# A change to a kernel

A Trainium2 kernel in Tile. Each change is traced through the code before it is run; then its result is given, and at the end why.

## The reference

~~~python
import jax, jax.numpy as jnp
from jax import lax
import numpy as np
D_MODEL = 1024
BATCH = 1
SEQ = 1024
DEPTH = 1
D_MIX = D_MODEL
D_POOL = D_MIX // 2
D_LRU = D_MIX - D_POOL
POOL_WINDOWS = (2, 4, 8, 16)
N_POOL_GROUPS = len(POOL_WINDOWS)
POOL_GROUP_WIDTH = D_POOL // N_POOL_GROUPS
LRU_HEADS = 8
LRU_BLOCK = D_LRU // LRU_HEADS
CONV_WIDTH = 4
LRU_C = 8.0
D_FF = 4 * D_MODEL
PLE_DIM = 256
RMS_EPS = 1e-6
D_IN_PROJ = D_POOL + D_LRU + D_LRU
kernel_name = "hybrid_pool_rglru_block"
def rms_norm(x, g):
    xf = x.astype(jnp.float32)
    y = xf * lax.rsqrt(jnp.mean(xf * xf, axis=-1, keepdims=True) + RMS_EPS)
    return (y * g.astype(jnp.float32)).astype(x.dtype)
def multiscale_pool_mixer(u, pool_w, pool_b, pool_scale):
    B, S, _ = u.shape
    ug = u.reshape(B, S, N_POOL_GROUPS, POOL_GROUP_WIDTH).astype(jnp.float32)
    csum = jnp.cumsum(ug, axis=1)
    t = jnp.arange(S)
    outs = []
    for g, w in enumerate(POOL_WINDOWS):
        c = csum[:, :, g]
        c_lag = jnp.pad(c, ((0, 0), (w, 0), (0, 0)))[:, :S]
        count = jnp.minimum(t + 1, w).astype(jnp.float32)
        outs.append((c - c_lag) / count[None, :, None] - ug[:, :, g])
    d = jnp.stack(outs, axis=2).astype(u.dtype)
    y = jnp.einsum('bsgc,gcd->bsgd', d, pool_w) + pool_b
    return y.reshape(B, S, D_POOL) * pool_scale
def causal_depthwise_conv(u, w, b):
    S = u.shape[1]
    upad = jnp.pad(u, ((0, 0), (CONV_WIDTH - 1, 0), (0, 0)))
    y = b
    for k in range(CONV_WIDTH):
        y = y + upad[:, k:k + S] * w[k]
    return y
def _linear_recurrence_combine(c1, c2):
    a1, b1 = c1
    a2, b2 = c2
    return a1 * a2, a2 * b1 + b2
def rg_lru(u, gate_a_w, gate_a_b, gate_x_w, gate_x_b, lru_L):
    B, S, W = u.shape
    uh = u.reshape(B, S, LRU_HEADS, LRU_BLOCK)
    r = jax.nn.sigmoid(jnp.einsum('bshi,hij->bshj', uh, gate_a_w) + gate_a_b).reshape(B, S, W)
    i = jax.nn.sigmoid(jnp.einsum('bshi,hij->bshj', uh, gate_x_w) + gate_x_b).reshape(B, S, W)
    log_a = LRU_C * r.astype(jnp.float32) * jax.nn.log_sigmoid(lru_L.astype(jnp.float32))
    a = jnp.exp(log_a)
    mult = jnp.sqrt(-jnp.expm1(2.0 * log_a))
    is_first = (jnp.arange(S) == 0)[None, :, None]
    mult = jnp.where(is_first, 1.0, mult)
    b = mult * (i * u).astype(jnp.float32)
    _, h = lax.associative_scan(_linear_recurrence_combine, (a, b), axis=1)
    return h.astype(u.dtype)
def setup_inputs(seed: int = 0) -> dict:
    key = jax.random.key(seed)
    ks = jax.random.split(key, 24)
    f32 = jnp.float32
    nrm = lambda k, shape, scale: jax.random.normal(k, shape, f32) * scale
    gain = lambda k, shape: 1.0 + 0.05 * jax.random.normal(k, shape, f32)
    L = DEPTH
    rad = jnp.sqrt(jax.random.uniform(ks[12], (L, D_LRU), f32, 0.9 ** 2, 0.999 ** 2))
    lru_L = jnp.log(rad) - jnp.log1p(-rad)
    return {
        "x": jax.random.normal(ks[0], (BATCH, SEQ, D_MODEL), f32),
        "p": jax.random.normal(ks[1], (DEPTH, BATCH, SEQ, PLE_DIM), f32),
        "norm_mix_g": gain(ks[2], (L, D_MODEL)),
        "w_in": nrm(ks[3], (L, D_MODEL, D_IN_PROJ), D_MODEL ** -0.5),
        "pool_w": nrm(ks[4], (L, N_POOL_GROUPS, POOL_GROUP_WIDTH, POOL_GROUP_WIDTH), POOL_GROUP_WIDTH ** -0.5),
        "pool_b": nrm(ks[5], (L, N_POOL_GROUPS, POOL_GROUP_WIDTH), 0.01),
        "pool_scale": gain(ks[6], (L, D_POOL)),
        "conv_w": nrm(ks[7], (L, CONV_WIDTH, D_LRU), CONV_WIDTH ** -0.5),
        "conv_b": nrm(ks[8], (L, D_LRU), 0.01),
        "gate_a_w": nrm(ks[9], (L, LRU_HEADS, LRU_BLOCK, LRU_BLOCK), LRU_BLOCK ** -0.5),
        "gate_a_b": nrm(ks[10], (L, LRU_HEADS, LRU_BLOCK), 0.01),
        "gate_x_w": nrm(ks[11], (L, LRU_HEADS, LRU_BLOCK, LRU_BLOCK), LRU_BLOCK ** -0.5),
        "gate_x_b": nrm(ks[13], (L, LRU_HEADS, LRU_BLOCK), 0.01),
        "lru_L": lru_L,
        "w_out": nrm(ks[14], (L, D_MIX, D_MODEL), D_MIX ** -0.5),
        "norm_mlp_g": gain(ks[15], (L, D_MODEL)),
        "w_up": nrm(ks[16], (L, D_MODEL, D_FF), D_MODEL ** -0.5),
        "w_down": nrm(ks[17], (L, D_FF, D_MODEL), D_FF ** -0.5),
        "norm_ple_g": gain(ks[18], (L, D_MODEL)),
        "w_ple_gate": nrm(ks[19], (L, D_MODEL, D_MODEL), D_MODEL ** -0.5),
        "b_ple_gate": nrm(ks[20], (L, D_MODEL), 0.01),
        "w_ple_proj": nrm(ks[21], (L, PLE_DIM, D_MODEL), PLE_DIM ** -0.5),
        "norm_final_g": gain(ks[22], (D_MODEL,)),
    }
def reference(x, p, norm_mix_g, w_in, pool_w, pool_b, pool_scale, conv_w, conv_b,
              gate_a_w, gate_a_b, gate_x_w, gate_x_b, lru_L, w_out, norm_mlp_g,
              w_up, w_down, norm_ple_g, w_ple_gate, b_ple_gate, w_ple_proj, norm_final_g):
    h = x
    for l in range(DEPTH):
        z = rms_norm(h, norm_mix_g[l])
        proj = z @ w_in[l]
        u_pool = proj[..., :D_POOL]
        u_lru = proj[..., D_POOL:D_POOL + D_LRU]
        u_gate = proj[..., D_POOL + D_LRU:]
        y_pool = multiscale_pool_mixer(u_pool, pool_w[l], pool_b[l], pool_scale[l])
        xb = causal_depthwise_conv(u_lru, conv_w[l], conv_b[l])
        y_lru = rg_lru(xb, gate_a_w[l], gate_a_b[l], gate_x_w[l], gate_x_b[l], lru_L[l])
        y_lru = y_lru * jax.nn.gelu(u_gate)
        h = h + jnp.concatenate([y_pool, y_lru], axis=-1) @ w_out[l]
        z = rms_norm(h, norm_mlp_g[l])
        h = h + jnp.square(jax.nn.relu(z @ w_up[l])) @ w_down[l]
        z = rms_norm(h, norm_ple_g[l])
        gate = jax.nn.sigmoid(z @ w_ple_gate[l] + b_ple_gate[l])
        h = h + gate * (p[l] @ w_ple_proj[l])
    return rms_norm(h, norm_final_g)
_drawn_inputs = setup_inputs
def setup_inputs(seed=0):
    import zlib
    import numpy as np
    out = dict(_drawn_inputs(seed))
    spreads = {}
    factors = {'pool_b': 8.0,
     'conv_b': 6.399,
     'gate_a_b': 64.0,
     'gate_x_b': 64.0,
     'norm_ple_g': 23.814,
     'b_ple_gate': 200.0}
    for name, (base, spread) in spreads.items():
        noise = np.random.default_rng([zlib.crc32(name.encode()), seed]).standard_normal(out[name].shape)
        drawn = base * np.exp(spread * noise) if base else spread * noise
        out[name] = __import__('jax').numpy.asarray(drawn.astype(out[name].dtype))
    for name, factor in factors.items():
        out[name] = (out[name] * factor).astype(out[name].dtype)
    return out
~~~

## The kernel

This version passes the check below.

~~~python
from contextlib import ExitStack
import concourse.bass as bass
import concourse.tile as tile
from concourse import mybir
from concourse._compat import with_exitstack
F32 = mybir.dt.float32
F32R = mybir.dt.float32r
AF = mybir.ActivationFunctionType
ALU = mybir.AluOpType
P = 128
S = 1024
D = 1024
DFF = 4096
HALF = 512
EPS = 1e-6
WARM = 17
LATER = ((), (0, 1), (2, 3), (4, 5), (6, 7), (), ())
LAST_POOL = (3, 6)
GROUPS = (slice(0, 512), slice(512, 768), slice(768, 1024))
NT = D // P
ORDER = ((0, 1, 2, 3, 4, 5, 6, 7), (2, 3, 4, 5, 6, 7, 0, 1), (0, 1, 4, 5, 6, 7, 2, 3))
FETCH = ((0, 1, 2, 3), (0, 1), (2, 3))
NLRU = 4
NPOOL = 4
WINDOWS = (2, 4, 8, 16)
TAPS = 4
CHUNK = 8
NCHUNK = DFF // P // CHUNK
NPAIR = DFF // P // 2
PLE = 256
COLS = {}
_n = 0
for _name, _w in (
    ("g_mix", 8), ("g_mlp", 8), ("g_ple", 8), ("g_fin", 8), ("pool_b", 4), ("pool_s", 4),
    ("conv_w", 16), ("conv_b", 4), ("ga_b", 4), ("gx_b", 4), ("lru_l", 4), ("b_ple", 8),
):
    COLS[_name] = _n
    _n += _w
NVEC = _n
@with_exitstack
def block_kernel(
    ctx: ExitStack,
    tc: tile.TileContext,
    xT: bass.AP,
    pT: bass.AP,
    vec: bass.AP,
    w_lru: bass.AP,
    w_in: bass.AP,
    pool_w: bass.AP,
    gates: bass.AP,
    w_out: bass.AP,
    w_up: bass.AP,
    w_down: bass.AP,
    w_gate: bass.AP,
    w_proj: bass.AP,
    outT: bass.AP,
):
    nc = tc.nc
    pool = ctx.enter_context(tc.tile_pool(name="pool", bufs=1))
    wp = ctx.enter_context(tc.tile_pool(name="wp", bufs=2))
    pp = ctx.enter_context(tc.tile_pool(name="pp", bufs=2, space=bass.MemoryType.PSUM))
    pd = ctx.enter_context(tc.tile_pool(name="pd", bufs=4, space=bass.MemoryType.PSUM))
    def fixed(name, dt):
        return pool.tile([P, S], dt, name=name)
    h_all = pool.tile([P, NT, S], F32, name="h")
    H = [h_all[:, i] for i in range(NT)]
    T = [fixed(f"t{i}", F32) for i in range(6)]
    A = [(fixed(f"ah{i}", F32R), fixed(f"al{i}", F32R)) for i in range(NT)]
    spaces = {}
    def space(name, n, dt):
        spaces[name] = ExitStack()
        sb = spaces[name].enter_context(tc.tile_pool(name=name, bufs=1))
        return [sb.tile([P, S], dt, name=f"{name}{i}") for i in range(n)]
    def leave(name):
        spaces.pop(name).close()
    def pairs(tiles):
        return list(zip(tiles[::2], tiles[1::2]))
    R = fixed("rstd", F32)
    HL = pool.tile([P, 4, HALF], F32R, name="hl")
    dram = ctx.enter_context(tc.tile_pool(name="act", bufs=1, space=bass.MemoryType.DRAM))
    ACT = [
        [[dram.tile([P, S], F32, name=f"act{c}_{ij}_{tp}") for tp in range(2)] for ij in range(4)]
        for c in range(NCHUNK)
    ]
    B = pairs(space("y", 12, F32R)) + pairs(space("y2", 4, F32R))
    def bank(name):
        return pd.tile([P, HALF], F32, tag="pd", name=name)
    def banks(name):
        return pp.tile([P, S], F32, tag="pp", name=name)
    HALVES = FIRST, SECOND = slice(0, HALF), slice(HALF, S)
    turn = []
    def psum(name, one=False):
        turn.append(name)
        if one or len(turn) % 2 == 1:
            return [(slice(0, S), banks(name))]
        return [(hs, bank(f"{name}_{hs.start}")) for hs in HALVES]
    def f32(ap):
        return ap.bitcast(F32)
    def col(name, i):
        c = COLS[name] + i
        return vecs[:, c : c + 1]
    def split(src, hi, lo, g=None, eng=None):
        if g is None:
            nc.scalar.activation(hi, src, AF.Copy)
            (eng or nc.vector).tensor_tensor(lo, src, f32(hi), ALU.subtract)
        else:
            nc.scalar.activation(hi, src, AF.Identity, scale=g)
            nc.vector.scalar_tensor_tensor(lo, src, g, f32(hi), ALU.mult, ALU.subtract)
    def raw_tile(name):
        return wp.tile([P, S], F32, tag="raw", name=f"{name}_raw")
    def weight_tiles(name):
        return [wp.tile([P, S], F32R, tag=f"w{x}", name=f"{name}_{x}") for x in ("hi", "lo")]
    def load_weights(src, name, width=S, eng=None):
        raw = raw_tile(name)[:, :width]
        hi, lo = (t[:, :width] for t in weight_tiles(name))
        nc.sync.dma_start(raw, src)
        split(raw, hi, lo, eng=eng)
        return hi, lo
    def split_weights(name, *srcs):
        hi, lo = weight_tiles(name)
        n = 0
        for src in srcs:
            w = src.shape[-1]
            split(src, hi[:, n : n + w], lo[:, n : n + w])
            n += w
        return [(hi[:, hs], lo[:, hs]) for hs in HALVES]
    def dv(op, to, x, y):
        nc.vector.tensor_tensor(to, x, y, op)
    def gp(op, to, x, y):
        nc.gpsimd.tensor_tensor(to, x, y, op)
    up_raw, up_spare = {}, []
    def load_up(m):
        if m >= NPAIR:
            return
        up_raw[m] = [raw_tile(f"wu{m}_{i}") for i in range(2)] if m % 2 == 0 else up_spare[:2]
        for i, hs in enumerate((slice(0, S), slice(S, 2 * S))):
            nc.sync.dma_start(up_raw[m][i], w_up[m][:, hs])
    def up_blocks(m):
        a, b = up_raw[m]
        return a, b, a[:, FIRST], a[:, SECOND], b[:, FIRST], b[:, SECOND]
    def up_step(m, step):
        name = f"wu{m}_{step}"
        if m == 0:
            if step == 0:
                load_up(0)
            a, b, a11, a12, a21, a22 = up_blocks(0)
            s1, s2 = (R[:, hs] for hs in HALVES)
            if step == 0:
                gp(ALU.add, s1, a21, a22)
                gp(ALU.subtract, s2, s1, a11)
                gp(ALU.subtract, a21, a11, a21)
                return split_weights(name, s2, a21)
            if step == 1:
                w = split_weights(name, a22, s1)
                load_up(1)
                return w
            if step == 2:
                w = split_weights(name, a)
                gp(ALU.subtract, a12, a12, s2)
                return w
            return split_weights(name, a12)
        a, b, a11, a12, a21, a22 = up_blocks(m)
        s1 = T[5][:, HALVES[m % 2]]
        if step == 0:
            w = split_weights(name, a)
            gp(ALU.add, s1, a21, a22)
            gp(ALU.subtract, a21, a11, a21)
            return w
        if step == 1:
            gp(ALU.subtract, a11, s1, a11)
            gp(ALU.subtract, a12, a12, a11)
            w = split_weights(name, a)
            load_up(m + 1)
            return w
        return split_weights(name, b if step == 2 else s1)
    W, X = {}, {}
    TYPES = ("P1", "P2", "P6", "P7", "P4", "P5", "P3")
    def load_w(c, ij):
        if c < NCHUNK:
            for qp in range(2):
                load_w_part(c, ij, qp)
    def load_w_part(c, ij, qp):
        if c < NCHUNK:
            nc.sync.dma_start(W[ij, qp], w_down[c, ij, qp])
    def load_x_part(c, ij, tp):
        if c < NCHUNK:
            nc.sync.dma_start(X[ij, tp], ACT[c][ij][tp])
    def down_step(c, kind, qp):
        name = f"wd{c}_{kind}_{qp}"
        w11, w12, w21, w22 = (W[ij, qp] for ij in range(4))
        s1 = T[4 + qp]
        if kind == "P1":
            return split_weights(name, w11)
        if kind == "P2":
            w = split_weights(name, w12)
            gp(ALU.add, s1, w21, w22)
            gp(ALU.subtract, w21, w11, w21)
            gp(ALU.subtract, w11, s1, w11)
            gp(ALU.subtract, w12, w12, w11)
            return w
        src, ij = {"P6": (w11, 0), "P7": (w21, 2), "P4": (w22, 3), "P5": (s1, None), "P3": (w12, 1)}[kind]
        w = split_weights(name, src)
        if ij is not None:
            load_w_part(c + 1, ij, qp)
        return w
    todo = [(load_weights, w_lru[k * P : (k + 1) * P, :], f"wl{k}", 3 * P) for k in range(NT)]
    todo += [(load_weights, w_in[i], f"wi{i}", S, nc.gpsimd if i < 3 else None) for i in range(9)]
    todo += [(load_weights, w_out[o], f"wo{o}") for o in range(NT)]
    todo += [(up_step, m, step) for m in range(NPAIR) for step in range(4)]
    todo += [
        (down_step, c, kind, qp) for c in range(NCHUNK) for kind in TYPES for qp in range(2)
    ]
    for g, os in enumerate(FETCH):
        todo += [
            (load_weights, w_gate[o], f"wg{g}_{o}", S, nc.gpsimd if g else None) for o in os
        ]
    todo.reverse()
    asked = []
    def ask():
        if todo:
            fn, *args = todo.pop()
            asked.append(fn(*args))
    def weights():
        ask()
        return asked.pop(0)
    def small_weights(name, raw):
        hi, lo = HL[:, 2], HL[:, 3]
        split(raw, hi, lo)
        return hi, lo
    def mm(parts, whi, wlo, zhi, zlo, first, last):
        outs = [
            (slice(hs.start + n, hs.start + min(n + HALF, w)), ps[:, n : min(n + HALF, w)])
            for hs, ps in parts
            for w in (hs.stop - hs.start,)
            for n in range(0, w, HALF)
        ]
        for w, z in ((whi, zhi), (whi, zlo), (wlo, zhi)):
            for hs, ps in outs:
                nc.tensor.matmul(
                    ps, w, z[:, hs],
                    start=first and z is zhi and w is whi,
                    stop=last and w is wlo,
                )
    def kblk(t, k):
        return t[:, k * P : (k + 1) * P]
    vecs = pool.tile([P, NVEC], F32, name="vecs")
    nc.scalar.dma_start(vecs, vec)
    ones_f = pool.tile([P, P], F32, name="ones_f")
    nc.gpsimd.memset(ones_f, 1.0)
    ones = pool.tile([P, P], F32R, name="ones")
    nc.vector.tensor_copy(ones, ones_f)
    eps = pool.tile([P, 1], F32, name="eps")
    nc.scalar.activation(eps, ones_f[:, :1], AF.Copy, scale=EPS)
    recip_t = pool.tile([P, 16], F32, name="recip_t")
    for i in range(16):
        nc.gpsimd.memset(recip_t[:, i : i + 1], float(i + 1))
    nc.vector.reciprocal(recip_t, recip_t)
    class Norm:
        def __init__(self, name, acc, tmp, eng=None):
            self.name, self.acc, self.tmp = name, acc, tmp
            self.eng = eng or nc.vector
            self.n = {}
        def add(self, t, hs=slice(0, S)):
            n = self.n.get(hs.start, 0)
            if n == 0:
                nc.scalar.activation(self.acc[:, hs], t[:, hs], AF.Square)
            else:
                sq = self.tmp[n % len(self.tmp)][:, hs]
                nc.scalar.activation(sq, t[:, hs], AF.Square)
                self.eng.tensor_tensor(self.acc[:, hs], self.acc[:, hs], sq, ALU.add)
            self.n[hs.start] = n + 1
        def sums(self, halves=HALVES):
            parts = []
            for hs in halves:
                n = hs.stop - hs.start
                j = (hs.start // HALF) % 2
                hi, lo = HL[:, 2 * j, :n], HL[:, 2 * j + 1, :n]
                o = bank(f"{self.name}_ps{hs.start}")[:, :n]
                nc.vector.tensor_copy(hi, self.acc[:, hs])
                nc.vector.tensor_tensor(lo, self.acc[:, hs], f32(hi), ALU.subtract)
                nc.tensor.matmul(o, ones, hi, start=True, stop=False)
                nc.tensor.matmul(o, ones, lo, start=False, stop=True)
                parts.append((hs, o))
            return parts
        def sums_of(self, hs, squares):
            o = bank(f"{self.name}_ps{hs.start}")[:, : hs.stop - hs.start]
            for n, sq in enumerate(squares):
                nc.tensor.matmul(o, ones_f, sq, start=n == 0, stop=n == len(squares) - 1)
            return [(hs, o)]
        def rstd(self, out, parts=None):
            for hs, o in parts or self.sums():
                nc.scalar.activation(out[:, hs], o, AF.Sqrt, bias=eps, scale=1.0 / D)
                nc.vector.reciprocal(out[:, hs], out[:, hs])
    norm = Norm("n0", T[0], T[1:3], nc.gpsimd)
    ps_l = [psum(f"ps_l{o}") for o in range(3)]
    for _ in range(WARM):
        nc.tensor.matmul(ps_l[2][0][1][:, :P], ones, ones, start=True, stop=True)
    for k in range(NT):
        for hs in HALVES if k == 0 else (slice(0, S),):
            nc.sync.dma_start(H[k][:, hs], xT[k * P : (k + 1) * P, hs])
            split(H[k][:, hs], A[k][0][:, hs], A[k][1][:, hs], col("g_mix", k))
            if hs.start == 0:
                if k == 0:
                    ask()
                elif k == 1:
                    ask()
                whi, wlo = weights() if k else asked.pop(0)
        norm.add(H[k])
        if k == NT - 1:
            norm.rstd(R)
        for o in range(3):
            mm(ps_l[o], kblk(whi, o), kblk(wlo, o), *A[k], k == 0, k == NT - 1)
    nc.gpsimd.memset(T[5], 0.0)
    rv = T[5].rearrange("p (n a t c) -> p n a t c", n=2, a=2, t=2)
    for pair in range(2):
        for a in range(2):
            for par in range(2):
                r = slice(64 * par, 64 * par + 64)
                nc.sync.dma_start(rv[r, pair, a, :, r], gates[pair, a, par])
    sp = pool.tile([P, 8, NLRU], F32, name="sp")
    c0 = COLS["lru_l"]
    lv = vecs[:, c0 : c0 + NLRU]
    neg, e, s, s2, poly, cpos, cneg = (sp[:, i] for i in range(7))
    nc.vector.tensor_scalar_mul(neg, lv, -1.0)
    nc.vector.tensor_tensor(e, lv, neg, ALU.max)
    nc.scalar.activation(e, e, AF.Exp, scale=-1.0)
    nc.vector.tensor_scalar_add(s, e, 2.0)
    nc.vector.reciprocal(s, s)
    nc.vector.tensor_tensor(s, s, e, ALU.mult)
    nc.vector.tensor_tensor(s2, s, s, ALU.mult)
    nc.vector.memset(poly, 1.0 / 19)
    for n in range(8, -1, -1):
        nc.vector.tensor_tensor(poly, poly, s2, ALU.mult)
        nc.vector.tensor_scalar_add(poly, poly, 1.0 / (2 * n + 1))
    nc.vector.tensor_tensor(poly, poly, s, ALU.mult)
    nc.vector.tensor_scalar(neg, neg, 0.0, 8.0, ALU.max, ALU.mult)
    nc.vector.scalar_tensor_tensor(cpos, poly, 16.0, neg, ALU.mult, ALU.add)
    nc.vector.tensor_scalar_mul(cneg, cpos, -1.0)
    def project(i):
        whi, wlo = weights()
        ps = psum(f"ps_i{i}")
        for k in range(NT):
            mm(ps, kblk(whi, k), kblk(wlo, k), *A[k], k == 0, k == NT - 1)
        return ps
    def normed(dst, parts):
        for hs, ps in parts:
            nc.vector.tensor_tensor(dst[:, hs], ps, R[:, hs], ALU.mult)
    def conv(o, ps):
        u, xb = (H[6], T[4])[o % 2], H[o]
        normed(u, ps)
        nc.scalar.activation(
            xb, u, AF.Identity, bias=col("conv_b", o), scale=col("conv_w", 4 * o + TAPS - 1)
        )
        for j in range(1, TAPS):
            nc.vector.scalar_tensor_tensor(
                xb[:, j:], u[:, : S - j], col("conv_w", 4 * o + TAPS - 1 - j), xb[:, j:],
                ALU.mult, ALU.add,
            )
        split(xb, *B[4 + o])
    LSETS = ((H[4], H[5], H[6]), (H[7], T[3], T[4]))
    gate_w, mix_w = {}, {}
    def ask_gates(pair):
        gate_w[pair] = small_weights(f"gw{pair}", T[5][:, pair * HALF : (pair + 1) * HALF])
    def ask_mix():
        raw = wp.tile([P, S], F32, tag="raw", name="pw_raw")[:, :HALF]
        nc.sync.dma_start(raw, pool_w)
        mix_w[0] = small_weights("pw", raw)
    def lru_gates(pair):
        hi, lo = gate_w[pair]
        for t in range(2):
            o = 2 * pair + t
            ct, rt, _ = LSETS[t]
            for a, (dst, b) in enumerate(((rt, "ga_b"), (ct, "gx_b"))):
                ps = psum(f"ps_g{a}{o}")
                mm(ps, kblk(hi, 2 * a + t), kblk(lo, 2 * a + t), *B[4 + o], True, True)
                for hs, part in ps:
                    nc.scalar.activation(dst[:, hs], part, AF.Sigmoid, bias=col(b, o))
            nc.gpsimd.tensor_tensor(H[o], H[o], ct, ALU.mult)
    def lru_scan(pair):
        for t in range(2):
            o = 2 * pair + t
            a, r, m = LSETS[t]
            nc.scalar.activation(a, r, AF.Exp, scale=cneg[:, o : o + 1])
            nc.scalar.activation(r, r, AF.Tanh, scale=cpos[:, o : o + 1])
            nc.scalar.activation(m, a, AF.Square)
            nc.vector.scalar_tensor_tensor(m, m, 1.0, r, ALU.add, ALU.mult)
        for t in range(2):
            o = 2 * pair + t
            a, r, m = LSETS[t]
            nc.scalar.activation(m, m, AF.Sqrt)
            nc.vector.memset(m[:, 0:1], 1.0)
            nc.vector.tensor_tensor(m, m, H[o], ALU.mult)
            nc.vector.tensor_tensor_scan(H[o], a, m, 0.0, ALU.mult, ALU.add)
    def gate_out(o, ps):
        g = (T[0], T[1], T[5])[o % 3]
        normed(g, ps)
        nc.scalar.activation(g, g, AF.Gelu_apprx_tanh)
        nc.vector.tensor_tensor(g, g, H[o], ALU.mult)
        split(g, *B[4 + o])
    def pool_windows(g, ps):
        w = WINDOWS[g]
        u, *st = T[:3]
        normed(u, ps)
        cur, step, n = u, 1, 0
        while step < w:
            nxt = st[n % 2]
            nc.gpsimd.tensor_tensor(nxt[:, step:], cur[:, step:], cur[:, : S - step], ALU.add)
            nc.vector.tensor_copy(nxt[:, :step], cur[:, :step])
            cur, step, n = nxt, 2 * step, n + 1
        nc.vector.tensor_tensor(cur[:, : w - 1], cur[:, : w - 1], recip_t[:, : w - 1], ALU.mult)
        nc.vector.tensor_tensor(cur[:, : w - 1], cur[:, : w - 1], u[:, : w - 1], ALU.subtract)
        nc.vector.scalar_tensor_tensor(
            cur[:, w - 1 :], cur[:, w - 1 :], 1.0 / w, u[:, w - 1 :], ALU.mult, ALU.subtract
        )
        split(cur, *B[g])
    def pool_mix(pair):
        whi, wlo = mix_w[0]
        for t in range(2):
            g = 2 * pair + t
            ps = psum(f"ps_p{g}")
            mm(ps, kblk(whi, g), kblk(wlo, g), *B[g], True, True)
            for hs, part in ps:
                nc.vector.tensor_scalar(
                    T[5][:, hs], part, col("pool_b", g), col("pool_s", g), ALU.add, ALU.mult
                )
            split(T[5], *B[g])
    conv(0, ps_l[0])
    conv(1, ps_l[1])
    ask_gates(0)
    conv(2, ps_l[2])
    conv(3, project(0))
    pool_windows(0, project(1))
    lru_gates(0)
    ask_gates(1)
    pool_windows(1, project(2))
    lru_scan(0)
    ps = project(3)
    lru_gates(1)
    ask_mix()
    pool_windows(2, ps)
    ps = project(4)
    pool_mix(0)
    pool_windows(3, ps)
    gate_out(0, project(5))
    lru_scan(1)
    gate_out(1, project(6))
    pool_mix(1)
    gate_out(2, project(7))
    gate_out(3, project(8))
    norm = Norm("n1", T[4], T[5:])
    for o in range(NT):
        whi, wlo = weights()
        nc.sync.dma_start(H[o], xT[o * P : (o + 1) * P, :])
        ps = psum(f"ps_o{o}")
        for k in range(NT):
            mm(ps, kblk(whi, k), kblk(wlo, k), *B[k], k == 0, k == NT - 1)
        for hs, part in ps:
            nc.vector.tensor_tensor(H[o][:, hs], H[o][:, hs], part, ALU.add)
        norm.add(H[o])
        z = T[o % 2]
        nc.scalar.activation(z, H[o], AF.Identity, scale=col("g_mlp", o))
        if o % 2 == 1:
            z11, z12, z21, z22 = (T[i][:, hs] for i in range(2) for hs in HALVES)
            t2, t3, t4, t1 = (T[i][:, hs] for i in (2, 3) for hs in HALVES)
            for to, x, y in ((t1, z12, z11), (t2, z22, t1), (t3, z22, z12), (t4, z21, t2)):
                nc.vector.tensor_tensor(to, x, y, ALU.subtract)
            split(T[2], *A[o // 2])
            split(T[3], *A[4 + o // 2])
    def half(pair, i):
        return pair[0][:, HALVES[i]], pair[1][:, HALVES[i]]
    def up_operand(kind, t):
        if kind in ("P6", "P7"):
            return half(A[t], int(kind == "P7"))
        if kind in ("P4", "P5"):
            return half(A[4 + t], int(kind == "P5"))
        if kind in ("P1", "P2"):
            return half(B[t], int(kind == "P2"))
        return half(B[4 + t // 2], t % 2)
    def mlp_bank(name):
        turn.append(name)
        return banks(name)[:, :HALF] if len(turn) % 3 == 0 else bank(name)
    def product(ps, w, operand, ts=range(4)):
        (whi, wlo) = w
        for t in ts:
            zhi, zlo = operand(t)
            mm([(FIRST, ps)], kblk(whi, t), kblk(wlo, t), zhi, zlo, t == 0, t == 3)
    def add(to, x, y=None, eng=None):
        (eng or nc.vector).tensor_tensor(to, to if y is None else y, x, ALU.add)
    def up_sums(m):
        c1, c2 = T[2 * (m % 2)], T[2 * (m % 2) + 1]
        c11, c12, c21, c22 = (c[:, hs] for c in (c1, c2) for hs in HALVES)
        return c1, c2, c11, c12, c21, c22, T[4 if m else 5][:, HALVES[m % 2]]
    def finish_up(m, c1, c2):
        c, t = divmod(m, 4)
        for i, x in enumerate((c1, c2)):
            nc.vector.scalar_tensor_tensor(x, x, 0.0, R, ALU.max, ALU.mult)
            nc.scalar.activation(x, x, AF.Square)
            for j, hs in enumerate(HALVES):
                nc.sync.dma_start(ACT[c][2 * i + j][t // 2][:, HALVES[t % 2]], x[:, hs])
    def copy(to, x):
        nc.scalar.activation(to, x, AF.Copy)
    leave("y2")
    up_spare += space("wu", 4, F32)
    for o in range(0, NT, 2):
        t = o // 2
        for i in range(2):
            split(H[o + i][:, FIRST], *half(B[t], i), col("g_mlp", o + i))
    for o in range(1, NT, 2):
        t = o // 2
        split(H[o][:, SECOND], *half(B[4 + t // 2], t % 2), col("g_mlp", o))
    def up_first():
        c1, c2, c11, c12, c21, c22, s = up_sums(0)
        ps = {}
        ws = {}
        for kinds in (("P6", "P7"), ("P4", "P5")):
            for kind, w in zip(kinds, weights()):
                ws[kind] = w
                ps[kind] = mlp_bank(f"ps_{kind}_u0")
                product(ps[kind], w, lambda t, kind=kind: up_operand(kind, t), range(3))
        for kind in ("P6", "P7", "P4", "P5"):
            product(ps[kind], ws[kind], lambda t, kind=kind: up_operand(kind, t), range(3, 4))
        copy(s, ps["P6"])
        add(c22, ps["P7"], s)
        add(c21, ps["P4"], c22)
        add(c22, ps["P5"])
        add(c12, ps["P5"], s)
        norm.rstd(R)
        ws["P1"], ws["P2"] = weights()
        ws["P3"], _ = weights()
        for kind in ("P1", "P2", "P3"):
            x = ps[kind] = mlp_bank(f"ps_{kind}_u0")
            product(x, ws[kind], lambda t, kind=kind: up_operand(kind, t))
            if kind == "P1":
                copy(c11, x)
                for to in (c12, c21, c22):
                    add(to, x)
            else:
                add(c11 if kind == "P2" else c12, x)
        finish_up(0, c1, c2)
    done = []
    def up_pair(m):
        c1, c2, c11, c12, c21, c22, s = up_sums(m)
        def of(kind, w):
            ps = mlp_bank(f"ps_{kind}_u{m}")
            product(ps, w, lambda t: up_operand(kind, t))
            return ps
        wa, wb = weights()
        copy(s, of("P1", wa))
        add(c11, of("P2", wb), s)
        if done:
            finish_up(*done.pop())
        wa, wb = weights()
        copy(c12, of("P3", wb))
        add(s, of("P6", wa))
        wa, wb = weights()
        if m == NPAIR - 1:
            open_down()
        add(c22, of("P7", wa), s)
        if m == NPAIR - 1:
            prepare(0)
            prepare(1)
        add(c21, of("P4", wb), c22)
        wa, _ = weights()
        p5 = of("P5", wa)
        add(c22, p5)
        add(c12, p5)
        add(c12, s, eng=nc.gpsimd)
        done.append((m, c1, c2))
        if m == NPAIR - 1:
            finish_up(*done.pop())
    NOPS = NCHUNK * len(TYPES)
    def ring(n):
        i = n % 3 if n < NOPS - len(TYPES) else n % 2
        return A[2 * i : 2 * i + 2]
    ring_of = [(n % 3 if n < NOPS - len(TYPES) else (n - NOPS + len(TYPES)) % 2) for n in range(NOPS)]
    ready = [0]
    def open_down():
        leave("wu")
        leave("y")
        tiles = space("wd", 16, F32)
        for i in range(4):
            for j in range(2):
                W[i, j] = tiles[2 * i + j]
                X[i, j] = tiles[8 + 2 * i + j]
        for j in range(2):
            load_x_part(0, 0, j)
            load_w_part(0, 0, j)
        for j in range(2):
            load_x_part(0, 2, j)
            load_w_part(0, 1, j)
        for j in range(2):
            load_x_part(0, 1, j)
            load_x_part(0, 3, j)
        for j in range(2):
            load_w_part(0, 2, j)
            load_w_part(0, 3, j)
    def sums(tp, op=gp):
        x11, x12, x21, x22 = (X[ij, tp] for ij in range(4))
        op(ALU.subtract, x12, x22, x12)
        op(ALU.add, x11, x12, x11)
        op(ALU.subtract, x21, x21, x11)
    def sums_t1(tp):
        gp(ALU.subtract, T[2 + tp], X[3, tp], X[0, tp])
    def prepare(n):
        assert n == ready[0]
        ready[0] += 1
        c, kind = n // len(TYPES), TYPES[n % len(TYPES)]
        for tp in range(2):
            x11, x12, x21, x22 = (X[ij, tp] for ij in range(4))
            t1 = T[2 + tp]
            src, ij = {
                "P1": (x11, None), "P2": (x21, None), "P6": (x11, 0), "P7": (x12, 1),
                "P4": (x21, 2), "P5": (t1, None), "P3": (x22, 3),
            }[kind]
            split(src, *A[2 * ring_of[n] + tp])
            if kind == "P2" and c:
                sums(tp)
                sums_t1(tp)
            if ij is not None:
                load_x_part(c + 1, ij, tp)
    def prepare_ahead(n):
        while ready[0] < NOPS and ready[0] <= n + 2 and ring_of[ready[0]] not in ring_of[n : ready[0]]:
            prepare(ready[0])
    def z3(k, hs):
        pair = A[4 + k // 2] if hs.start < HALF else A[k // 2]
        n = (k % 2) * HALF + hs.start % HALF
        return [x[:, n : n + hs.stop - hs.start] for x in pair]
    def ple_in(o, hs, norm):
        split(H[o][:, hs], *z3(o, hs), col("g_ple", o))
        norm.add(H[o], hs)
    def down(n):
        c, kind = divmod(n, len(TYPES))
        kind = TYPES[kind]
        last = c == NCHUNK - 1
        def operand(t):
            return half(A[2 * ring_of[n] + t // 2], t % 2)
        for q in range(NT // 2):
            if q % 2 == 0:
                ws = weights()
            if n == 0:
                if q > 1:
                    sums(q - 2, dv)
            elif n == 1 and q == 0:
                sums_t1(0)
                sums_t1(1)
                prepare_ahead(0)
            elif q == int(not last):
                prepare_ahead(n)
            if q == 2 and n == NOPS - 1:
                open_ple()
            d1, d2 = 2 * q, 2 * q + 1
            c11, c12, c21, c22 = (H[d][:, hs] for d in (d1, d2) for hs in HALVES)
            u = T[q // 2][:, HALVES[q % 2]]
            x = mlp_bank(f"ps_{kind}_d{c}_{q}")
            product(x, ws[q % 2], operand)
            if kind == "P1":
                copy(u, x)
                add(c11, x)
            elif kind == "P2":
                add(c11, x)
                if last:
                    ple_in(d1, FIRST, norm2)
            elif kind == "P6":
                add(u, x)
                add(c12, u, eng=nc.gpsimd)
            elif kind == "P7":
                add(u, x)
                add(c21, u, eng=nc.gpsimd)
                add(c22, u, eng=nc.gpsimd)
            elif kind == "P4":
                add(c21, x)
                if last:
                    ple_in(d2, FIRST, norm2)
            elif kind == "P5":
                add(c12, x)
                add(c22, x)
            else:
                add(c12, x)
        if last and kind == "P5":
            norm2.rstd(R, norm2.sums((FIRST,)))
    def open_ple():
        leave("wd")
        B[:] = pairs(space("ple", 16, F32R))
        ple_operands()
    ple = []
    def ple_operands():
        for k, (rp, rw) in enumerate(((T[4], T[5]), (T[3], T[4]))):
            nc.sync.dma_start(rp, pT[k * P : (k + 1) * P, :])
            split(rp, *B[k])
            nc.sync.dma_start(rw, w_proj[k * P : (k + 1) * P, :])
            split(rw, *B[2 + k])
            ple.append((*B[k], *B[2 + k]))
    up_first()
    for m in range(1, NPAIR):
        up_pair(m)
    norm2 = Norm("n2", X[0, 0], [X[0, 1]])
    for n in range(NOPS):
        down(n)
    norm2 = Norm("n2b", T[0], T[1:3])
    fin = Norm("n3", T[0], T[1:3])
    rfin = T[5]
    gate_p, held, squares = {}, [], [T[0][:, GROUPS[-1]]]
    root = pool.tile([P, 1], F32, name="root")
    def ple_psum(g, hs, o):
        turn.append(o)
        if len(turn) % 2 == 1:
            ps = banks(f"ps_e{g}_{o}")
            pair = ps[:, :HALF], ps[:, HALF:]
        else:
            pair = bank(f"ps_e{g}_{o}"), bank(f"ps_j{g}_{o}")
        return [x[:, : hs.stop - hs.start] for x in pair]
    def ple_gate(g, hs, o, pg):
        if o in FETCH[g]:
            gate_p[o] = weights()
        whi, wlo = gate_p[o]
        for k in range(NT):
            zhi, zlo = z3(k, hs)
            mm([(slice(0, hs.stop - hs.start), pg)], kblk(whi, k), kblk(wlo, k), zhi, zlo, k == 0, k == NT - 1)
    def ple_proj(hs, o, pj):
        for k, (hi, lo, wh, wl) in enumerate(ple):
            mm([(hs, pj)], kblk(wh, o), kblk(wl, o), hi, lo, k == 0, k == len(ple) - 1)
    def ple_out(hs, o, pg, pj, add=True, last=False):
        t = T[3 + o % 2][:, : hs.stop - hs.start]
        hv = H[o][:, hs]
        nc.vector.tensor_tensor(t, pg, R[:, hs], ALU.mult)
        nc.scalar.activation(t, t, AF.Sigmoid, bias=col("b_ple", o))
        if last:
            nc.scalar.activation(root, t[:, :1], AF.Sqrt)
        e = T[3 + (o + last) % 2][:, : hs.stop - hs.start]
        nc.vector.tensor_tensor(e, t, pj, ALU.mult)
        nc.vector.tensor_tensor(hv, hv, e, ALU.add)
        if add:
            fin.add(H[o], hs)
    out_v = outT.rearrange("(o p) s -> p o s", p=P)
    def store(os, hs):
        nc.sync.dma_start(out_v[:, os, hs], h_all[:, os, hs])
    def finish(hs):
        fin.rstd(rfin, fin.sums((hs,)))
        for o in range(NT):
            hv = H[o][:, hs]
            nc.vector.scalar_tensor_tensor(hv, hv, col("g_fin", o), rfin[:, hs], ALU.mult, ALU.mult)
            if o % 4 == 3:
                store(slice(o - 3, o + 1), hs)
    def finish_last(hs, tiles, end, squares):
        fin.rstd(rfin, fin.sums_of(hs, squares))
        for n, o in enumerate(tiles):
            hv = H[o][:, hs]
            eng = nc.gpsimd if n in LAST_POOL else nc.vector
            eng.tensor_tensor(hv, hv, rfin[:, hs], ALU.mult)
            if n % 2 == 1:
                store(slice(o - 1, o + 1), hs)
        hv = H[end][:, hs]
        nc.vector.scalar_tensor_tensor(hv, hv, col("g_fin", end), rfin[:, hs], ALU.mult, ALU.mult)
        store(slice(end - 1, end + 1), hs)
    for g, hs in enumerate(GROUPS):
        for n, o in enumerate(ORDER[g]):
            pg, pj = ple_psum(g, hs, o)
            if g == 0 and n < 2:
                ple_gate(g, hs, o, pg)
                held.append((o, pg, pj))
                if n == 0:
                    continue
                for o, pg, pj in held:
                    ple_proj(hs, o, pj)
                for o, pg, pj in held:
                    ple_out(hs, o, pg, pj)
            else:
                ple_proj(hs, o, pj)
                ple_gate(g, hs, o, pg)
            if g == 0 and 1 <= n < 5:
                raw = wp.tile([P, S], F32, tag="raw", name=f"wg0_{n + 3}_raw")
                nc.sync.dma_start(raw, w_gate[n + 3])
                split(raw, *B[n + 3], eng=nc.gpsimd)
                gate_p[n + 3] = B[n + 3]
            end = g == len(GROUPS) - 1
            if g > 0 or n > 1:
                ple_out(hs, o, pg, pj, not end or n < 6, end and n == NT - 1)
            if g == 0 and n > 0:
                for o in LATER[n - 1]:
                    ple_in(o, SECOND, norm2)
                if n == NT - 2:
                    norm2.rstd(R, norm2.sums((SECOND,)))
            if end:
                hv = H[o][:, hs]
                if n >= 6:
                    sq = T[1 + n % 2][:, hs]
                    nc.scalar.activation(sq, hv, AF.Square)
                    squares.append(sq)
                if n < NT - 1:
                    nc.scalar.activation(hv, hv, AF.Identity, scale=col("g_fin", o))
            if g > 0 and n == 2:
                finish(GROUPS[g - 1])
    finish_last(GROUPS[-1], ORDER[-1][:-1], ORDER[-1][-1], squares)
    leave("ple")
def kernel(
    x, p, norm_mix_g, w_in, pool_w, pool_b, pool_scale, conv_w, conv_b,
    gate_a_w, gate_a_b, gate_x_w, gate_x_b, lru_L, w_out, norm_mlp_g,
    w_up, w_down, norm_ple_g, w_ple_gate, b_ple_gate, w_ple_proj, norm_final_g,
):
    import numpy as np
    import concourse.bacc as bacc
    from concourse.bass_utils import run_bass_kernel_spmd
    def c(a):
        return np.ascontiguousarray(a)
    def cols(a):
        return np.asarray(a).reshape(-1, P).T
    def tiles(w):
        w = np.asarray(w)
        return c(w.reshape(w.shape[0] // P, P, w.shape[1] // P, P).transpose(2, 1, 0, 3)).reshape(
            w.shape[1] // P, P, w.shape[0]
        )
    wi = np.asarray(w_in)[0]
    first = wi[:, 512 : 512 + 3 * P]
    rest = np.concatenate([wi[:, 512 + 3 * P : 1024], wi[:, :512], wi[:, 1024:]], axis=1)
    conv = np.asarray(conv_w)[0].reshape(TAPS, NLRU, P).transpose(2, 1, 0).reshape(P, NLRU * TAPS)
    vec = np.concatenate(
        [
            cols(norm_mix_g), cols(norm_mlp_g), cols(norm_ple_g), cols(norm_final_g), cols(pool_b),
            cols(pool_scale), conv, cols(conv_b), cols(gate_a_b), cols(gate_x_b), cols(lru_L),
            cols(b_ple_gate),
        ],
        axis=1,
    )
    gates = np.stack([np.asarray(g)[0].reshape(2, 2, 2, 64, 64) for g in (gate_a_w, gate_x_w)])
    gates = gates.transpose(1, 0, 3, 4, 2, 5)
    wu = np.asarray(w_up)[0].reshape(NT // 2, 2, P, NPAIR, 2, P).transpose(3, 2, 4, 1, 0, 5)
    wd = np.asarray(w_down)[0].reshape(NCHUNK, CHUNK // 2, 2, P, 2, 2, 2, P)
    wd = wd.transpose(0, 6, 2, 4, 3, 5, 1, 7)
    ins = {
        "xT": c(np.asarray(x)[0].T),
        "pT": c(np.asarray(p)[0, 0].T),
        "vec": c(vec),
        "w_lru": c(first),
        "w_in": tiles(rest),
        "pool_w": c(np.asarray(pool_w)[0].transpose(1, 0, 2)).reshape(P, NPOOL * P),
        "gates": c(gates),
        "w_out": tiles(np.asarray(w_out)[0]),
        "w_up": c(wu).reshape(NPAIR, P, 2 * D),
        "w_down": c(wd).reshape(NCHUNK, 4, 2, P, S),
        "w_gate": tiles(np.asarray(w_ple_gate)[0]),
        "w_proj": c(np.asarray(w_ple_proj)[0]),
    }
    nc = bacc.Bacc("TRN2", target_bir_lowering=False, num_devices=1, dynamic_dma_scratch_size=2048)
    args = [
        nc.dram_tensor(f"in_{n}", a.shape, mybir.dt.from_np(a.dtype), kind="ExternalInput").ap()
        for n, a in ins.items()
    ]
    args.append(nc.dram_tensor("outT", (D, S), F32, kind="ExternalOutput").ap())
    with tile.TileContext(nc) as tc:
        block_kernel(tc, *args)
    r = run_bass_kernel_spmd(nc, [{f"in_{n}": a for n, a in ins.items()}], core_ids=[0])
    return c(r.results[0]["outT"].T)[None]
~~~

## The check

Each version is built for the chip and then run in the instruction-level simulator with its race detector on. The run must end, and the outputs must be finite and agree with the reference within bounds. A version can fail by a data race, a semaphore race, a deadlock, NaN or inf, wrong values, a read of memory that it has not written, or a refusal by the build. The simulator fills memory that was never written with NaN and refuses most reads of bytes that still belong to an earlier tile. Tile gives a tile its slot at its first write; tiles of one tag take their slots in the order in which the code first writes them, while other ready work may be reordered; a deadlock over slots is found when the kernel is built.

## Change 1, to the kernel above

~~~diff
--- before.py
+++ after.py
@@ -67,9 +67,9 @@
     T = [fixed(f"t{i}", F32) for i in range(6)]
     A = [(fixed(f"ah{i}", F32R), fixed(f"al{i}", F32R)) for i in range(NT)]
     spaces = {}
-    def space(name, n, dt):
+    def space(name, n, dt, side="left"):
         spaces[name] = ExitStack()
-        sb = spaces[name].enter_context(tc.tile_pool(name=name, bufs=1))
+        sb = spaces[name].enter_context(tc.tile_pool(name=name, bufs=1, side=side))
         return [sb.tile([P, S], dt, name=f"{name}{i}") for i in range(n)]
     def leave(name):
         spaces.pop(name).close()
@@ -82,7 +82,7 @@
         [[dram.tile([P, S], F32, name=f"act{c}_{ij}_{tp}") for tp in range(2)] for ij in range(4)]
         for c in range(NCHUNK)
     ]
-    B = pairs(space("y", 12, F32R)) + pairs(space("y2", 4, F32R))
+    B = pairs(space("y", 12, F32R)) + pairs(space("y2", 4, F32R, "right"))
     def bank(name):
         return pd.tile([P, HALF], F32, tag="pd", name=name)
     def banks(name):
@@ -132,7 +132,7 @@
     def load_up(m):
         if m >= NPAIR:
             return
-        up_raw[m] = [raw_tile(f"wu{m}_{i}") for i in range(2)] if m % 2 == 0 else up_spare[:2]
+        up_raw[m] = [raw_tile(f"wu{m}_{i}") for i in range(2)] if m % 2 == 0 else up_spare
         for i, hs in enumerate((slice(0, S), slice(S, 2 * S))):
             nc.sync.dma_start(up_raw[m][i], w_up[m][:, hs])
     def up_blocks(m):
@@ -174,7 +174,12 @@
             return w
         return split_weights(name, b if step == 2 else s1)
     W, X = {}, {}
-    TYPES = ("P1", "P2", "P6", "P7", "P4", "P5", "P3")
+    KINDS = [
+        (c, kind)
+        for c in range(NCHUNK)
+        for kind in ("P1", "P2", *(("P6", "P7") if c else ("P7", "P6")), "P4", "P5", "P3")
+    ]
+    NOPS = len(KINDS)
     def load_w(c, ij):
         if c < NCHUNK:
             for qp in range(2):
@@ -185,6 +190,9 @@
     def load_x_part(c, ij, tp):
         if c < NCHUNK:
             nc.sync.dma_start(X[ij, tp], ACT[c][ij][tp])
+    def s2_s4(qp):
+        gp(ALU.subtract, W[0, qp], T[4 + qp], W[0, qp])
+        gp(ALU.subtract, W[1, qp], W[1, qp], W[0, qp])
     def down_step(c, kind, qp):
         name = f"wd{c}_{kind}_{qp}"
         w11, w12, w21, w22 = (W[ij, qp] for ij in range(4))
@@ -195,21 +203,21 @@
             w = split_weights(name, w12)
             gp(ALU.add, s1, w21, w22)
             gp(ALU.subtract, w21, w11, w21)
-            gp(ALU.subtract, w11, s1, w11)
-            gp(ALU.subtract, w12, w12, w11)
+            if c:
+                s2_s4(qp)
             return w
         src, ij = {"P6": (w11, 0), "P7": (w21, 2), "P4": (w22, 3), "P5": (s1, None), "P3": (w12, 1)}[kind]
         w = split_weights(name, src)
         if ij is not None:
             load_w_part(c + 1, ij, qp)
+        if (c, kind) == (0, "P7"):
+            s2_s4(qp)
         return w
     todo = [(load_weights, w_lru[k * P : (k + 1) * P, :], f"wl{k}", 3 * P) for k in range(NT)]
     todo += [(load_weights, w_in[i], f"wi{i}", S, nc.gpsimd if i < 3 else None) for i in range(9)]
     todo += [(load_weights, w_out[o], f"wo{o}") for o in range(NT)]
     todo += [(up_step, m, step) for m in range(NPAIR) for step in range(4)]
-    todo += [
-        (down_step, c, kind, qp) for c in range(NCHUNK) for kind in TYPES for qp in range(2)
-    ]
+    todo += [(down_step, c, kind, qp) for c, kind in KINDS for qp in range(2)]
     for g, os in enumerate(FETCH):
         todo += [
             (load_weights, w_gate[o], f"wg{g}_{o}", S, nc.gpsimd if g else None) for o in os
@@ -500,7 +508,7 @@
     def copy(to, x):
         nc.scalar.activation(to, x, AF.Copy)
     leave("y2")
-    up_spare += space("wu", 4, F32)
+    X[0, 0], X[0, 1], *up_spare = space("wu", 4, F32, "right")
     for o in range(0, NT, 2):
         t = o // 2
         for i in range(2):
@@ -545,6 +553,8 @@
             product(ps, w, lambda t: up_operand(kind, t))
             return ps
         wa, wb = weights()
+        if m == NPAIR - 1:
+            preload_down()
         copy(s, of("P1", wa))
         add(c11, of("P2", wb), s)
         if done:
@@ -568,43 +578,41 @@
         done.append((m, c1, c2))
         if m == NPAIR - 1:
             finish_up(*done.pop())
-    NOPS = NCHUNK * len(TYPES)
-    def ring(n):
-        i = n % 3 if n < NOPS - len(TYPES) else n % 2
-        return A[2 * i : 2 * i + 2]
-    ring_of = [(n % 3 if n < NOPS - len(TYPES) else (n - NOPS + len(TYPES)) % 2) for n in range(NOPS)]
+    LAST = NOPS - NOPS // NCHUNK
+    ring_of = [n % 3 if n < LAST else (n - LAST) % 2 for n in range(NOPS)]
     ready = [0]
+    def preload_down():
+        for qp in range(2):
+            W[0, qp] = raw_tile(f"w11_{qp}")
+            load_w_part(0, 0, qp)
+            load_x_part(0, 0, qp)
     def open_down():
-        leave("wu")
         leave("y")
-        tiles = space("wd", 16, F32)
-        for i in range(4):
+        tiles = space("wd", 12, F32)
+        for i in range(1, 4):
             for j in range(2):
-                W[i, j] = tiles[2 * i + j]
-                X[i, j] = tiles[8 + 2 * i + j]
-        for j in range(2):
-            load_x_part(0, 0, j)
-            load_w_part(0, 0, j)
+                W[i, j], X[i, j] = tiles[:2]
+                del tiles[:2]
         for j in range(2):
             load_x_part(0, 2, j)
             load_w_part(0, 1, j)
-        for j in range(2):
-            load_x_part(0, 1, j)
-            load_x_part(0, 3, j)
+        for i in (1, 3):
+            for j in range(2):
+                load_x_part(0, i, j)
         for j in range(2):
             load_w_part(0, 2, j)
             load_w_part(0, 3, j)
-    def sums(tp, op=gp):
-        x11, x12, x21, x22 = (X[ij, tp] for ij in range(4))
-        op(ALU.subtract, x12, x22, x12)
-        op(ALU.add, x11, x12, x11)
-        op(ALU.subtract, x21, x21, x11)
-    def sums_t1(tp):
+    def sum_t3(tp, op=gp):
+        op(ALU.subtract, X[1, tp], X[3, tp], X[1, tp])
+    def sum_t2_t4(tp, op=gp):
+        op(ALU.add, X[0, tp], X[1, tp], X[0, tp])
+        op(ALU.subtract, X[2, tp], X[2, tp], X[0, tp])
+    def sum_t1(tp):
         gp(ALU.subtract, T[2 + tp], X[3, tp], X[0, tp])
     def prepare(n):
         assert n == ready[0]
         ready[0] += 1
-        c, kind = n // len(TYPES), TYPES[n % len(TYPES)]
+        c, kind = KINDS[n]
         for tp in range(2):
             x11, x12, x21, x22 = (X[ij, tp] for ij in range(4))
             t1 = T[2 + tp]
@@ -614,9 +622,10 @@
             }[kind]
             split(src, *A[2 * ring_of[n] + tp])
             if kind == "P2" and c:
-                sums(tp)
-                sums_t1(tp)
-            if ij is not None:
+                sum_t3(tp)
+                sum_t2_t4(tp)
+                sum_t1(tp)
+            if ij is not None and n != 2:
                 load_x_part(c + 1, ij, tp)
     def prepare_ahead(n):
         while ready[0] < NOPS and ready[0] <= n + 2 and ring_of[ready[0]] not in ring_of[n : ready[0]]:
@@ -629,8 +638,7 @@
         split(H[o][:, hs], *z3(o, hs), col("g_ple", o))
         norm.add(H[o], hs)
     def down(n):
-        c, kind = divmod(n, len(TYPES))
-        kind = TYPES[kind]
+        c, kind = KINDS[n]
         last = c == NCHUNK - 1
         def operand(t):
             return half(A[2 * ring_of[n] + t // 2], t % 2)
@@ -639,11 +647,17 @@
                 ws = weights()
             if n == 0:
                 if q > 1:
-                    sums(q - 2, dv)
-            elif n == 1 and q == 0:
-                sums_t1(0)
-                sums_t1(1)
-                prepare_ahead(0)
+                    sum_t3(q - 2, dv)
+            elif n == 1:
+                if q == 0:
+                    prepare(2)
+                elif q > 1:
+                    sum_t2_t4(q - 2, dv)
+                    load_x_part(1, 1, q - 2)
+            elif n == 2 and q == 0:
+                sum_t1(0)
+                sum_t1(1)
+                prepare_ahead(2)
             elif q == int(not last):
                 prepare_ahead(n)
             if q == 2 and n == NOPS - 1:
@@ -660,9 +674,15 @@
                 add(c11, x)
                 if last:
                     ple_in(d1, FIRST, norm2)
+            elif n == 2:
+                add(c21, x)
+                add(c22, x)
             elif kind == "P6":
                 add(u, x)
                 add(c12, u, eng=nc.gpsimd)
+                if n == 3:
+                    add(c21, u, eng=nc.gpsimd)
+                    add(c22, u, eng=nc.gpsimd)
             elif kind == "P7":
                 add(u, x)
                 add(c21, u, eng=nc.gpsimd)
@@ -680,7 +700,8 @@
             norm2.rstd(R, norm2.sums((FIRST,)))
     def open_ple():
         leave("wd")
-        B[:] = pairs(space("ple", 16, F32R))
+        leave("wu")
+        B[:] = pairs(space("ple", 12, F32R)) + pairs(space("ple2", 4, F32R, "right"))
         ple_operands()
     ple = []
     def ple_operands():
@@ -792,6 +813,7 @@
                 finish(GROUPS[g - 1])
     finish_last(GROUPS[-1], ORDER[-1][:-1], ORDER[-1][-1], squares)
     leave("ple")
+    leave("ple2")
 def kernel(
     x, p, norm_mix_g, w_in, pool_w, pool_b, pool_scale, conv_w, conv_b,
     gate_a_w, gate_a_b, gate_x_w, gate_x_b, lru_L, w_out, norm_mlp_g,
~~~

### Trace

1. Hunks in order.
 - `space` takes `side`. `y2` (4 tiles), `wu` (4) and later `ple2` (4) go to the right.
 - `load_up` uses `up_spare` whole for odd m.
 - `TYPES` becomes `KINDS`, in which chunk 0 runs P7 before P6. `NOPS` moves up.
 - `s2_s4(qp)` is split out of the P2 weight step. For c = 0 it runs in the P7 step.
 - `X[0,0]` and `X[0,1]` come from `wu`. `W[0,qp]` comes from tag `raw`, filled in `preload_down`.
 - `open_down` no longer leaves `wu`, and `wd` shrinks to 12 tiles.
 - `sums` is cut into `sum_t3` and `sum_t2_t4`, and `sums_t1` becomes `sum_t1`.
 - `down` has new branches for n = 1, 2 and 3.
 - `open_ple` leaves `wd` and `wu`, and opens `ple` (12) and `ple2` (4).

2. Space per partition.
 - Fixed tiles: h 32768, T 24576, A 65536, R 4096, HL 8192.
 - `wp`: three tags × 2 × 4096 = 24576.
 - Small tiles: vecs 320, ones 2×512, eps 32, recip_t 64, sp 128, root 32, together 1600.
 - Movable tiles: 16×4096 = 65536, before and after the change, whether y+y2, y+wu, wd+wu or ple+ple2.
 - Sum: 226880. The limit is 224 KiB less the 2048 scratch and small reserves, about 227,200, so about 300 bytes stay free. Every movable tile is a multiple of 4096, so moving four to the right adds no padding by itself. How the builder places a right-hand pool is not in the printed lines.

3. Do pools close in stack order? On the left, y closes in `open_down` before `wd` opens, and `wd` closes before `ple` opens. On the right, y2 closes before `wu`, and `wu` before `ple2`. Neither side has a pool left above the one being closed.

4. Is `up_spare` bound before use? It is rebound in `block_kernel`, whose cell `load_up` reads. The first odd load is `load_up(1)` in `up_step(0,1)`. `weights()` stays one request ahead, so the o = 7 call requests only `up_step(0,0)`. Step 1 is requested at the first call in `up_first`, after the rebinding. The starred target leaves two tiles, which `a, b = up_raw[m]` needs.

5. Tag `raw` has two slots, and `W[0,0]` and `W[0,1]` take both. Who held them?
 - m = 14 (even) did. Its last raw read is step 2, `split_weights(name, b)`, since step 3 reads T[5].
 - At `preload_down` in `up_pair(15)`, the first `weights()` has returned (15,0) and requested (15,1). All four steps of m = 14 are already emitted, so both slots drain without needing anything later.
 - `load_up(16)` returns early, so nothing asks for a raw tile inside the down phase before down(27).
 - The next request is `w_gate[0]`, made in down(27) at q = 2. The last access of `W[0,qp]` is the split in (3, P6), since `load_w_part(4,...)` does nothing. The slots free long before; no cycle forms.

6. Preloaded data. `load_x_part(0,0,qp)` reads `ACT[0][0][qp]`, written by `finish_up` for m = 0..3, which was emitted by `up_pair(4)`. `wu0` and `wu1` have no earlier user. `open_down` takes six pairs from 12 tiles for i = 1, 2, 3. Its loads cover X and W for 1, 2 and 3, so all sixteen blocks of chunk 0 are filled. Step (0,P1,0) unpacks all W names. It is requested at the fourth `weights()` of `up_pair(15)`, and `open_down` runs after the third.

7. Does leaving `y` there cut a live operand? P1, P2 and P3 read B[0..5] and were emitted earlier. P6, P7, P4 and P5 read A.

8. Weight side, chunk 0, qp = 0.
 - P1 splits w11.
 - P2 splits w12, sets s1 = w21+w22 in T[4], then w21 = w11−w21 with w11 still original.
 - P7 splits that w21 and loads the next w21. Then w11 = s1−w11 and w12 = w12−w11.
 - P6 splits the new w11 and loads the next. P4 uses w22, P5 s1, P3 w12.
 Does the early reload of w21 harm `s2_s4`? That function reads only T[4], W[0] and W[1]. Both P7 requests precede both P6 requests in `todo`. Every value equals the old one.

9. Operand side, chunk 0.
 - down(0), q = 2 and 3: X1 = X3−X1 for tp 0 and 1.
 - down(1), q = 0: `prepare(2)`, with `ready` at 2, so the assert holds. P7 splits X1 into ring 2, A[4] and A[5], whose up-phase readers were emitted. The load is withheld by `n != 2`.
 - down(1), q = 2 and 3: X0 = X0+X1, X2 = X2−X0, then X1 of chunk 1 is fetched. X1's last read is the first of those two operations, so the fetch follows it. X0 and X2 originals were split by `prepare(0)` and `prepare(1)`.
 - down(2), q = 0: T[2+tp] = X3−X0. Then `prepare_ahead(2)` runs `prepare(3)` (P6, X0, ring 0, load X0) and `prepare(4)` (P4, X2, ring 1, load X2). 5 > 4 stops it.
 - down(2), q = 1 reaches the general branch and again finds 5 > 4.
 T[2] and T[3] were the sums of m = 15; its `finish_up` was emitted before, so Tile makes the write wait for its DMAs.

10. Later trips.
 - n = 3 prepares 5 (P5, ring 2), n = 4 prepares 6 (P3, loads X3), n = 5 prepares 7.
 - n = 6 prepares 8: (1,P2) splits X2, then t3, t2, t4, t1, the old order. All four chunk-1 loads are in place: X1 in down(1), X0 in `prepare(3)`, X2 in `prepare(4)`, X3 in `prepare(6)`.
 - `LAST` = 28−7 = 21, giving the old rings.

11. Products. Before, c12 took P1+P6, and c21 and c22 took P1+P6+P7. Now n = 2 adds P7 straight to c21 and c22. The test `elif n == 2` stands ahead of the P7 branch, so u stays P1. At n = 3, u = P1+P6 is added to c12, c21 and c22. The sums are equal up to rounding. At n ≥ 7 P6 comes first, as before. DVE and GpSimd adds on one H half are ordered by Tile's dependencies.

12. Could `norm2` overwrite X[0,·] too early? Its accumulator is X[0,0], first written in down(22) by `ple_in`. At q = 0 of that step `prepare_ahead(22)` runs `prepare(23)` first: ring 0 is not in [1]. X[0] is split there, and T[2+tp] was already made by `prepare(22)`. The last read is `norm2.sums((FIRST,))` at n = 26, before `leave("wu")` in n = 27. The later norm uses T[0].

13. Leftovers. The old function `sums(tp, op)` and `TYPES` have no remaining use. `ple` and `ple2` give eight pairs, so B[4..7] exist for the gate weights. New GpSimd operands are all SBUF, as the Trainium skill's "PSUM — Partial Sum Buffer" demands, because GpSimd has no PSUM access. PSUM bank calls keep their number and order.

14. Weighing. No fault was found. The riskiest access is W[0,qp] in the raw slots, closed by `if m >= NPAIR: return` and by `w_gate` being requested only in down(27). Next is the early X1 refill, closed by `n != 2` and its place after `sum_t2_t4`. What remains open is the tight right-hand placement. The forecast is a pass.

Verdict before the run: it passes the check (chance of passing: 90 in 100).

### Result

The version passed the check.

## Why change 1 passed

A near version gave wrong values:

~~~text
output 0 (1, 1024, 1024): relative error 3.968e-01 (under 2e-2 is asked for); farthest at (0, 321, 446): 1.5998378992080688 for -1.6567189693450928
~~~

From that version to this one:

~~~diff
--- before.py
+++ after.py
@@ -626,5 +626,5 @@
                 sum_t2_t4(tp)
                 sum_t1(tp)
-            if ij is not None:
+            if ij is not None and n != 2:
                 load_x_part(c + 1, ij, tp)
     def prepare_ahead(n):
@@ -654,4 +654,5 @@
                 elif q > 1:
                     sum_t2_t4(q - 2, dv)
+                    load_x_part(1, 1, q - 2)
             elif n == 2 and q == 0:
                 sum_t1(0)
~~~

The easiest place to break is the refill of `X[1, tp]` for chunk 1. With P7 moved to n = 2, `prepare(2)` runs in down(1) at q = 0 and splits `X[1, tp]`, which `sum_t3` has turned into t3. That same t3 is still needed at q = 2 and 3 by `op(ALU.add, X[0, tp], X[1, tp], X[0, tp])`.

In the near version, `if ij is not None:` sends `load_x_part(1, 1, tp)` out directly after the split. Tile keeps conflicting accesses to one tile in program order, so the DMA comes first and t2 becomes chunk 0's x11 plus chunk 1's raw x12. The P6, P4 and P5 operands of chunk 0 are then finite but wrong, which fits the message: relative error 3.968e-01, no race. That these operands carry the error is read from the code; the message gives only an output element.

The passing version holds the load back with `n != 2` and issues `load_x_part(1, 1, q - 2)` after `sum_t2_t4(q - 2, dv)`, the last read of t3. For c ≥ 1, `prepare` of P2 makes all sums before P7's split and load, so no exception is needed there. The deciding rule, last read before refill in program order, comes from the code and Tile's ordering, not from a skill page.

On a chip. No chip run of this version is shown, and a pass in the simulator leaves that open.

The trace in hindsight. Step 9 decided it: split at q = 0, sums at q = 2 and 3, fetch after them, load withheld by `n != 2`. Recounts agree: 226880 of about 227,200 bytes, about 300 free; 56 down weight steps, so `w_gate[0]` is asked for in down(27) at q = 2; `prepare(23)` precedes the first `norm2` write in down(22). Step 14 ranked the raw slots above the X1 refill; the near run demonstrates the second, while a fault in the first is not run. Step 2 left the placement of right-hand pools to lines not printed; the pass settles that the build accepts it.

To carry over. When a reordering moves a buffer's split ahead of sums that still read the same buffer, check that the refill tied to that split is issued after the last of those sums, especially in the first chunk where the sums are scheduled separately.
